# MLP first matmul, Winograd pair products: how the three partial products share the two PSUM banks of a pair

A Trainium2 kernel in Tile, reviewed for correctness before it was run.

## The reference

~~~python
import math
import jax, jax.numpy as jnp
from jax import lax
import numpy as np
D_MODEL = 1024
BATCH = 1
SEQ = 512
DEPTH = 2
N_MIXERS = 2
CHUNK = 64
A_HEADS = 8
A_DK = 128
A_DV = 128
A_CONV = 5
A_W = A_HEADS * A_DK
A_VW = A_HEADS * A_DV
A_CONV_CH = 2 * A_W + A_VW
A_IN = 2 * A_W + 2 * A_VW + 4 * A_HEADS
B_HEADS = 4
B_DK = 128
B_DV = 256
B_RANK = 16
B_TAU = 16.0
B_KW = B_HEADS * B_DK
B_VW = B_HEADS * B_DV
B_IN = 2 * B_KW + 2 * B_VW + 2 * B_RANK
D_FF = 4 * D_MODEL
DEEPNORM_ALPHA = (2 * DEPTH) ** 0.25
DEEPNORM_BETA = (8 * DEPTH) ** -0.25
LN_EPS = 1e-5
RMS_EPS = 1e-6
N_A_LAYERS = (DEPTH + 1) // 2
N_B_LAYERS = DEPTH // 2
kernel_name = "hybrid_gdn_gla_deepnorm_encoder"
F32 = jnp.float32
def _layernorm(x, g, b):
    xf = x.astype(F32)
    mu = jnp.mean(xf, axis=-1, keepdims=True)
    xc = xf - mu
    var = jnp.mean(xc * xc, axis=-1, keepdims=True)
    return (xc * lax.rsqrt(var + LN_EPS) * g.astype(F32) + b.astype(F32)).astype(x.dtype)
def _rmsnorm(x, g):
    return x * lax.rsqrt(jnp.mean(x * x, axis=-1, keepdims=True) + RMS_EPS) * g.astype(F32)
def _l2norm(x):
    return x * lax.rsqrt(jnp.sum(x * x, axis=-1, keepdims=True) + 1e-6)
def _flip(t):
    return jnp.flip(t, axis=2)
def _depthwise_conv(u, w):
    k = w.shape[0]
    return lax.conv_general_dilated(
        u, w[:, None, :], window_strides=(1,), padding=[(k // 2, k // 2)],
        dimension_numbers=("NWC", "WIO", "NWC"), feature_group_count=u.shape[-1])
def _gated_delta_chunked(q, k, v, beta, g):
    bn, h, s, dk = q.shape
    dv = v.shape[-1]
    n = s // CHUNK
    q = q.reshape(bn, h, n, CHUNK, dk)
    k = k.reshape(bn, h, n, CHUNK, dk)
    v = v.reshape(bn, h, n, CHUNK, dv)
    beta = beta.reshape(bn, h, n, CHUNK)
    gc = jnp.cumsum(g.reshape(bn, h, n, CHUNK), axis=-1)
    causal = jnp.tril(jnp.ones((CHUNK, CHUNK), bool))
    strict = jnp.tril(jnp.ones((CHUNK, CHUNK), bool), -1)
    decay_mat = jnp.exp(jnp.where(causal, gc[..., :, None] - gc[..., None, :], -jnp.inf))
    kb = k * beta[..., None]
    a_mat = jnp.where(strict, jnp.einsum('bhncd,bhnsd->bhncs', kb, k) * decay_mat, 0.0)
    lhs = a_mat + jnp.eye(CHUNK, dtype=F32)
    rhs = jnp.concatenate([v * beta[..., None], kb * jnp.exp(gc)[..., None]], axis=-1)
    sol = lax.linalg.triangular_solve(lhs, rhs, left_side=True, lower=True, unit_diagonal=True)
    u, w = sol[..., :dv], sol[..., dv:]
    qk = jnp.einsum('bhncd,bhnsd->bhncs', q, k) * decay_mat
    q_dec = q * jnp.exp(gc)[..., None]
    k_dec = k * jnp.exp(gc[..., -1:] - gc)[..., None]
    g_last = jnp.exp(gc[..., -1])
    xs = tuple(jnp.moveaxis(t, 2, 0) for t in (qk, q_dec, k_dec, u, w, g_last))
    def step(state, inp):
        qk_c, qd_c, kd_c, u_c, w_c, gl_c = inp
        v_new = u_c - jnp.einsum('bhcd,bhde->bhce', w_c, state)
        o = jnp.einsum('bhcd,bhde->bhce', qd_c, state) + jnp.einsum('bhcs,bhse->bhce', qk_c, v_new)
        state = state * gl_c[..., None, None] + jnp.einsum('bhcd,bhce->bhde', kd_c, v_new)
        return state, o
    s0 = jnp.zeros((bn, h, dk, dv), F32)
    _, o = lax.scan(step, s0, xs)
    return jnp.moveaxis(o, 0, 2).reshape(bn, h, s, dv)
def _gla_chunked(q, k, v, log_a):
    bn, h, s, dk = q.shape
    dv = v.shape[-1]
    n = s // CHUNK
    def to_chunks(t):
        return jnp.moveaxis(t.reshape(bn, h, n, CHUNK, t.shape[-1]), 2, 0)
    qc, kc, vc = to_chunks(q), to_chunks(k), to_chunks(v)
    bc = jnp.cumsum(to_chunks(log_a), axis=3)
    causal = jnp.tril(jnp.ones((CHUNK, CHUNK), bool))[:, :, None]
    def step(state, inp):
        q_c, k_c, v_c, b_c = inp
        dec = jnp.exp(jnp.where(causal, b_c[:, :, :, None, :] - b_c[:, :, None, :, :], -jnp.inf))
        scores = jnp.einsum('bhid,bhjd,bhijd->bhij', q_c, k_c, dec)
        o = jnp.einsum('bhid,bhde->bhie', q_c * jnp.exp(b_c), state) + jnp.einsum('bhij,bhje->bhie', scores, v_c)
        b_last = b_c[:, :, -1:, :]
        state = jnp.exp(b_last[:, :, 0, :])[..., None] * state + jnp.einsum(
            'bhjd,bhje->bhde', k_c * jnp.exp(b_last - b_c), v_c)
        return state, o
    s0 = jnp.zeros((bn, h, dk, dv), F32)
    _, o = lax.scan(step, s0, (qc, kc, vc, bc))
    return jnp.moveaxis(o, 0, 2).reshape(bn, h, s, dv)
def _mixer_gdn(h, w_in, conv_w, a_log, dt_bias, norm_g, w_out):
    bn, s, _ = h.shape
    proj = jnp.matmul(h, w_in).astype(F32)
    qkv = jax.nn.silu(_depthwise_conv(proj[..., :A_CONV_CH], conv_w.astype(F32)))
    z = proj[..., A_CONV_CH:A_CONV_CH + A_VW]
    ba = proj[..., A_CONV_CH + A_VW:].reshape(bn, s, 2, 2, A_HEADS)
    def heads(t, d):
        return t.reshape(bn, s, A_HEADS, d).transpose(0, 2, 1, 3)
    q = _l2norm(heads(qkv[..., :A_W], A_DK)) * (A_DK ** -0.5)
    k = _l2norm(heads(qkv[..., A_W:2 * A_W], A_DK))
    v = heads(qkv[..., 2 * A_W:], A_DV)
    beta = jax.nn.sigmoid(ba[:, :, 0]).transpose(2, 0, 3, 1)
    g = (-jnp.exp(a_log.astype(F32)) * jax.nn.softplus(ba[:, :, 1] + dt_bias.astype(F32))).transpose(2, 0, 3, 1)
    o_f = _gated_delta_chunked(q, k, v, beta[0], g[0])
    o_b = _flip(_gated_delta_chunked(_flip(q), _flip(k), _flip(v), _flip(beta[1]), _flip(g[1])))
    o = (o_f + o_b).transpose(0, 2, 1, 3)
    o = _rmsnorm(o, norm_g) * jax.nn.silu(z.reshape(bn, s, A_HEADS, A_DV))
    return jnp.matmul(o.reshape(bn, s, A_VW).astype(w_out.dtype), w_out)
def _mixer_gla(h, w_in, gate_w2, gate_b, norm_g, w_out):
    bn, s, _ = h.shape
    proj = jnp.matmul(h, w_in).astype(F32)
    def heads(t, d):
        return t.reshape(bn, s, B_HEADS, d).transpose(0, 2, 1, 3)
    q = heads(proj[..., :B_KW], B_DK) * (B_DK ** -0.5)
    k = heads(proj[..., B_KW:2 * B_KW], B_DK)
    v = heads(proj[..., 2 * B_KW:2 * B_KW + B_VW], B_DV)
    r = proj[..., 2 * B_KW + B_VW:2 * B_KW + 2 * B_VW]
    gl = proj[..., 2 * B_KW + 2 * B_VW:].reshape(bn, s, 2, B_RANK)
    gate_logit = jnp.einsum('bsnr,nrk->nbsk', gl, gate_w2.astype(F32)) + gate_b.astype(F32)[:, None, None, :]
    log_a = (jax.nn.log_sigmoid(gate_logit) / B_TAU).reshape(2, bn, s, B_HEADS, B_DK).transpose(0, 1, 3, 2, 4)
    o_f = _gla_chunked(q, k, v, log_a[0])
    o_b = _flip(_gla_chunked(_flip(q), _flip(k), _flip(v), _flip(log_a[1])))
    o = (o_f + o_b).transpose(0, 2, 1, 3)
    o = _rmsnorm(o, norm_g) * jax.nn.silu(r.reshape(bn, s, B_HEADS, B_DV))
    return jnp.matmul(o.reshape(bn, s, B_VW).astype(w_out.dtype), w_out)
def _sq_relu_mlp(h, w1, w2):
    a = jax.nn.relu(jnp.matmul(h, w1))
    return jnp.matmul(a * a, w2)
def setup_inputs(seed: int = 0) -> dict:
    key = jax.random.key(seed)
    ks = jax.random.split(key, 20)
    nrm = jax.random.normal
    x = nrm(ks[0], (BATCH, SEQ, D_MODEL), F32)
    a_w_in = nrm(ks[1], (N_A_LAYERS, D_MODEL, A_IN), F32) * D_MODEL ** -0.5
    a_conv = nrm(ks[2], (N_A_LAYERS, A_CONV, A_CONV_CH), F32) * A_CONV ** -0.5
    a_alog = jnp.log(jax.random.uniform(ks[3], (N_A_LAYERS, 2, A_HEADS), F32, 1.0, 16.0))
    dt = jnp.exp(jax.random.uniform(ks[4], (N_A_LAYERS, 2, A_HEADS), F32, math.log(1e-3), math.log(1e-1)))
    a_dt_bias = dt + jnp.log(-jnp.expm1(-dt))
    a_norm_g = 1.0 + 0.02 * nrm(ks[5], (N_A_LAYERS, A_DV), F32)
    a_w_out = nrm(ks[6], (N_A_LAYERS, A_VW, D_MODEL), F32) * (A_VW ** -0.5 * DEEPNORM_BETA)
    b_w_in = nrm(ks[7], (N_B_LAYERS, D_MODEL, B_IN), F32) * D_MODEL ** -0.5
    b_gate_w2 = nrm(ks[8], (N_B_LAYERS, 2, B_RANK, B_KW), F32) * B_RANK ** -0.5
    b_gate_b = 0.1 * nrm(ks[9], (N_B_LAYERS, 2, B_KW), F32)
    b_norm_g = 1.0 + 0.02 * nrm(ks[10], (N_B_LAYERS, B_DV), F32)
    b_w_out = nrm(ks[11], (N_B_LAYERS, B_VW, D_MODEL), F32) * (B_VW ** -0.5 * DEEPNORM_BETA)
    ln1_g = 1.0 + 0.02 * nrm(ks[12], (DEPTH, D_MODEL), F32)
    ln1_b = 0.02 * nrm(ks[13], (DEPTH, D_MODEL), F32)
    mlp_w1 = nrm(ks[14], (DEPTH, D_MODEL, D_FF), F32) * D_MODEL ** -0.5
    mlp_w2 = nrm(ks[15], (DEPTH, D_FF, D_MODEL), F32) * (D_FF ** -0.5 * DEEPNORM_BETA)
    ln2_g = 1.0 + 0.02 * nrm(ks[16], (DEPTH, D_MODEL), F32)
    ln2_b = 0.02 * nrm(ks[17], (DEPTH, D_MODEL), F32)
    return {"x": x, "a_w_in": a_w_in, "a_conv": a_conv, "a_alog": a_alog, "a_dt_bias": a_dt_bias,
            "a_norm_g": a_norm_g, "a_w_out": a_w_out, "b_w_in": b_w_in, "b_gate_w2": b_gate_w2,
            "b_gate_b": b_gate_b, "b_norm_g": b_norm_g, "b_w_out": b_w_out, "ln1_g": ln1_g,
            "ln1_b": ln1_b, "mlp_w1": mlp_w1, "mlp_w2": mlp_w2, "ln2_g": ln2_g, "ln2_b": ln2_b}
def reference(x, a_w_in, a_conv, a_alog, a_dt_bias, a_norm_g, a_w_out, b_w_in, b_gate_w2,
              b_gate_b, b_norm_g, b_w_out, ln1_g, ln1_b, mlp_w1, mlp_w2, ln2_g, ln2_b):
    for i in range(DEPTH):
        j = i // N_MIXERS
        if i % N_MIXERS == 0:
            m = _mixer_gdn(x, a_w_in[j], a_conv[j], a_alog[j], a_dt_bias[j], a_norm_g[j], a_w_out[j])
        else:
            m = _mixer_gla(x, b_w_in[j], b_gate_w2[j], b_gate_b[j], b_norm_g[j], b_w_out[j])
        x = _layernorm(DEEPNORM_ALPHA * x + m.astype(x.dtype), ln1_g[i], ln1_b[i])
        x = _layernorm(DEEPNORM_ALPHA * x + _sq_relu_mlp(x, mlp_w1[i], mlp_w2[i]).astype(x.dtype), ln2_g[i], ln2_b[i])
    return x
_drawn_inputs = setup_inputs
def setup_inputs(seed=0):
    import zlib
    import numpy as np
    out = dict(_drawn_inputs(seed))
    spreads = {}
    factors = {'a_norm_g': 8.0, 'b_gate_b': 6.308, 'b_norm_g': 8.0}
    for name, (base, spread) in spreads.items():
        noise = np.random.default_rng([zlib.crc32(name.encode()), seed]).standard_normal(out[name].shape)
        drawn = base * np.exp(spread * noise) if base else spread * noise
        out[name] = __import__('jax').numpy.asarray(drawn.astype(out[name].dtype))
    for name, factor in factors.items():
        out[name] = (out[name] * factor).astype(out[name].dtype)
    return out
~~~

## The kernel before

This version passed the check below.

Parts that the change does not touch are left out, as marked.

~~~python
import contextlib
import math
import numpy as np
import concourse.bass as bass
from concourse import mybir
from concourse.masks import make_identity
F32 = mybir.dt.float32
F32R = mybir.dt.float32r
BF16 = mybir.dt.bfloat16
F16 = mybir.dt.float16
AF = mybir.ActivationFunctionType
ALU = mybir.AluOpType
AX = mybir.AxisListType
PSUM = bass.MemoryType.PSUM
P = 128
S = 512
D = 1024
KT = D // P
NT = S // P
FF = 4096
ALPHA = 4.0 ** 0.25
LN_EPS = 1e-5
RMS_EPS = 1e-6
class Ctx:
    def __init__(self, tc, nc, pools):
# ... lines 26 to 28 left out
        self.ident = self.const.tile([P, P], F32, name="ident")
        make_identity(nc_, self.ident[:, :])
        self.bias = {}
        for i, v in enumerate((LN_EPS, RMS_EPS, -0.5 * math.log(P), 1.0 / D, -1.0 / D)):
            self.bias[v] = self.const.tile([P, 1], F32, name=f"bias{i}")
# ... lines 34 to 36 left out
        for pool, n in ((self.const, 24), (self.small, 8)):
            nc.vector.memset(pool.tile([P, n], F32, name="room", bufs=1), 0.0)
# ... lines 39 to 47 left out
    def in_order(self, engine):
# ... lines 49 to 53 left out
        for i in list(traced[start:]):
            if i.engine == engine:
                if prev is not None:
                    self.tc.add_manual_dep(
# ... lines 58 to 61 left out
    def banks(self, **bufs):
        with contextlib.ExitStack() as es:
            self.psum = {tag: es.enter_context(self.tc.tile_pool(name="ps" + tag, bufs=n, space=PSUM))
                         for tag, n in bufs.items()}
            yield
    def bank(self, shape, dt, name, tag):
        return self.psum[tag].tile(list(shape), dt, name=name, tag=tag)
    def wtile(self, name, shape, at=0):
        t = self.whl.tile([P, D + 32], F32R, name=name, tag=name)
        return t[:, at // 4:at // 4 + math.prod(shape[1:])].rearrange("p (a b) -> p a b", b=shape[-1])
    def split(self, src, shape, pool=None, by_dma=False, at=0):
# ... lines 73 to 75 left out
        else:
            pool, hi, lo, bufs = pool
            if pool:
                hi = pool.tile(shape, F32R, name=hi, tag=hi, bufs=bufs)
                lo = pool.tile(shape, F32R, name=lo, tag=lo, bufs=bufs)
# ... lines 81 to 87 left out
    def wcols(self, w, c0, n=P, pool=None, late=(), by_dma=False, at=0):
        st = self.wst.tile([P, KT, n], F32, name="wst", tag="wst")
# ... lines 90 to 94 left out
    def wrows(self, w, r0, c0, pool=None):
        st = self.wst.tile([P, 2, 512], F32, name="wst", tag="wst")
        self.dma(st, w[r0 // (2 * P), c0 // 512])
        return self.split(st, [P, 2, 512], pool)
    def mm3(self, ps, ah, al, bh, bl, start, stop, **kw):
        mm = self.nc.tensor.matmul
        mm(ps, ah, bh, start=start, stop=False, **kw)
        mm(ps, ah, bl, start=False, stop=False, **kw)
        self.last_mm = mm(ps, al, bh, start=False, stop=stop, **kw)
    def proj_cm(self, w, c0, tag, n=P, name="pj", parts=None):
        wh, wl = parts or self.wcols(w, c0, n)
        ps = self.bank([P, S], F32, name=name, tag=tag)
# ... lines 107 to 110 left out
    def proj_halves(self, specs, between=None, at={}):
        out = [self.bank([P, S], F32, name=name, tag=tag) for _, name, tag in specs]
        for hf in range(2):
            sl = slice(hf * 256, hf * 256 + 256)
            for i, (ps, ((wh, wl), _, _)) in enumerate(zip(out, specs)):
                n = wh.shape[-1]
                for k in range(KT):
                    if (hf, i, k) in at:
                        at[hf, i, k]()
                    if wl is None:
                        self.nc.tensor.matmul(ps[:n, sl], wh[:, k, :], self.xth[:, k, sl], start=k == 0, stop=False)
                        self.nc.tensor.matmul(ps[:n, sl], wh[:, k, :], self.xtl[:, k, sl], start=False, stop=k == KT - 1)
                        continue
                    self.mm3(ps[:n, sl], wh[:, k, :], wl[:, k, :], self.xth[:, k, sl], self.xtl[:, k, sl],
# ... lines 125 to 140 left out
    def new_x(self):
        self.xth = self.big.tile([P, KT, S], F32R, name="xth", tag="xth")
        self.xtl = self.big.tile([P, KT, S], F32R, name="xtl", tag="xtl")
# ... lines 144 to 155 left out
    def rsqrt(self, out, x, n, eps, times=None):
        nc = self.nc
        y = self.small.tile([P, n], F32, name="rsy", tag="rsy")
        t = self.small.tile([P, n], F32, name="rst", tag="rst")
# ... lines 160 to 164 left out
        if times is not None:
            yt = self.small.tile([P, n], F32, name="rsv", tag="rsv")
# ... lines 167 to 177 left out
    def layernorm(self, z, out, par, last=False, sums=None):
        nc = self.nc
        st = self.small.tile([P, 2, 6], F32, name="bst", tag="bst")
        mv = self.small.tile([P, 2], F32, name="bmv", tag="bmv")
        rstd = self.small.tile([P, 1], F32, name="rstd", tag="rstd")
        if sums:
            sums, junk = sums
            sq = self.small.tile([P, 2], F32, name="lnq", tag="lnq")
# ... lines 186 to 207 left out
    def norm_halves(self, z, par, s, vs, order, by_dma=None):
        nc = self.nc
        V, A = nc.vector, nc.scalar
        mv = self.small.tile([P, 2], F32, name="bmv", tag="bmv")
        tv = self.small.tile([P, 2], F32, name="lnt", tag="lnt")
        rstd = self.small.tile([P, 1], F32, name="rstd", tag="rstd")
# ... lines 214 to 227 left out
    def new_xt(self):
        self.xt = [self.big.tile([P, D], F32, name=f"xt{t}", tag=f"xt{t}") for t in range(NT)]
# ... lines 230 to 256 left out
    def out_last(self, w, ks, lhs, z, tags, par, homes=None, xtags=("tp",), ahead=None, in_ps=True):
# ... lines 258 to 262 left out
        if not in_ps:
            sums = [self.small.tile([P, 2], F32, name="lns", tag="lns") for t in range(NT)]
            stats = [[self.small.tile([P, 2], F32, name=f"lnv{q}", tag=f"lnv{q}") for q in range(2)] for t in range(NT)]
        pss = {}
        for t, hf in [(t, hf) for t in range(NT - 2) for hf in range(2)] + [(NT - 2, 0), (NT - 1, 0), (NT - 2, 1), (NT - 1, 1)]:
            sl = slice(t * P, (t + 1) * P)
            ps = pss[t, hf] = self.bank([P, 512], F32, name="ob", tag=tags[hf % len(tags)])
            if in_ps:
                nc.tensor.matmul(ps, self.ident, z[t][hf], start=True, stop=False)
            for i, k in enumerate(ks[hf]):
                ah, al = lhs(k, sl)
# ... lines 274 to 288 left out
def mlp(c, w1, w2, g, b, out=None, extra=None, room=0):
    tc, nc = c.tc, c.nc
    V, A, T = nc.vector, nc.scalar, nc.tensor
    G = 4
    GF = FF // G // P
    HF = GF // 2
    HT = S // 2
    with c.banks(pj=2, X=2, Y=2, Z=2), tc.tile_pool(name="mlp", bufs=2) as pool:
# ... lines 297 to 299 left out
        RING = {"ah": ("ah", "al", 2), "w2": ("w2h", "w2l", 3), "raw": ("w2r", "w2r", 8)}
        def ring(name):
            return (pool, *RING[name])
        def gap(n):
            if n:
                V.memset(pool.tile([P, n // 4], F32, name="gap", tag=f"gap{n}", bufs=1), 0.0)
# ... lines 306 to 309 left out
        def raw():
            return pool.tile([P, 2, 512], F32, name="w2r", tag="w2r", bufs=8)
        def load(gi, i, j, where=None):
            for q in range(2):
                blocks[i, j, q] = t = where.tile([P, 2, 512], F32, name="wst", tag="wst") if where else raw()
# ... lines 315 to 335 left out
        def new_h():
            return [pool.tile([P, HF, S], F32, name="h", tag="h", bufs=3) for _ in range(2)]
        def x_blocks(xa):
            lh, rh = slice(0, HT), slice(HT, S)
            k0, k1 = slice(0, KT // 2), slice(KT // 2, KT)
            def parts_of(k, t):
                return c.xth[:, k, t], c.xtl[:, k, t]
            def whole(k, t):
                f = raw().rearrange("p a (b t) -> p (a b) t", t=HT)
                hi, lo = parts_of(k, t)
                V.tensor_tensor(f, hi.bitcast(F32), lo.bitcast(F32), ALU.add)
                return f
            with tc.issue_after(c.last_lo.ins):
                f11, f12, f21, f22 = whole(k0, lh), whole(k1, lh), whole(k0, rh), whole(k1, rh)
            yield
            V.tensor_tensor(f22, f22, f21, ALU.subtract)
            V.tensor_tensor(f21, f11, f21, ALU.subtract)
            V.scalar_tensor_tensor(f11, f22, -1.0, f11, ALU.mult, ALU.subtract)
            V.scalar_tensor_tensor(f12, f12, -1.0, f11, ALU.mult, ALU.subtract)
            yield
            xa.update({1: parts_of(k0, lh), 2: parts_of(k1, lh), 4: parts_of(k1, rh)})
            gap(96)
            for i, f in ((5, f22), (6, f11), (7, f21), (3, f12)):
                xa[i] = c.split(f, [P, KT // 2, HT], pool=(pool, f"xh{i}", f"xl{i}", 1))
            yield
        class Pair:
            def __init__(self, gi, p):
                self.gi, self.p = gi, p
                self.t = []
                for j in range(2):
                    t = c.wst.tile([P, KT, P], F32, name="wst", tag="wst")
                    c.dma(t, w1[gi * GF + 2 * p + j])
                    self.t.append(t)
            def prepare(self):
                (t0, t1), h = self.t, KT // 2
                plus = lambda a, b: V.tensor_tensor(a, a, b, ALU.add)
                w12 = c.split(t0, [P, KT, P], at=64)
                plus(t0[:, :h, :], t1[:, :h, :])
                plus(t1[:, :h, :], t1[:, h:, :])
                plus(t0[:, h:, :], t0[:, :h, :])
                w5 = [c.wtile(n, [P, KT, P], 64) for n in ("wh", "wl")]
                A.copy(w5[0][:, :h, :], t0[:, :h, :])
                V.tensor_tensor(w5[1][:, :h, :], t0[:, :h, :], w5[0][:, :h, :].bitcast(F32), ALU.subtract)
                plus(t0[:, :h, :], t1[:, h:, :])
                plus(t0[:, h:, :], t1[:, h:, :])
                lo, hi = slice(0, h), slice(h, KT)
                self.w = {1: (w12, lo), 2: (w12, hi), 5: (w5, lo)}
            def late(self, j, products):
                w = c.split(self.t[j], [P, KT, P], at=64)
                self.w.update({products[0]: (w, slice(0, KT // 2)), products[1]: (w, slice(KT // 2, KT))})
            def mm(self, ps, i, new=True):
                (wh, wl), sl = self.w[i]
                wh, wl = wh[:, sl, :], wl[:, sl, :]
                xh, xl = xa[i]
                for k in range(KT // 2):
                    c.mm3(ps, wh[:, k, :], wl[:, k, :], xh[:, k, :], xl[:, k, :], new and k == 0, k == KT // 2 - 1,
                          skip_group_check=True)
            def products(self, h):
                f = 2 * self.p
                h0, h1 = [h[f // HF][:, (f + j) % HF, :] for j in range(2)]
                l, r = slice(0, HT), slice(HT, S)
                x, yz = c.bank([P, 2, HT], F32, name="fx", tag="pj"), c.bank([P, 2, HT], F32, name="fyz", tag="pj")
                X, Z, Y = x[:, 0, :], yz[:, 0, :], yz[:, 1, :]
                self.mm(X, 1)
                A.copy(h0[:, l], X)
                yield
                self.mm(Z, 2)
                with tc.high_priority(offset=200):
                    V.tensor_tensor(h0[:, l], h0[:, l], Z, ALU.add)
                yield
                self.mm(X, 6, False)
                A.copy(h1[:, l], X)
                yield
                self.mm(Y, 5, False)
                A.copy(h1[:, r], Y)
                yield
                self.mm(X, 7, False)
                with tc.high_priority(offset=200):
                    V.tensor_tensor(h1[:, r], h1[:, r], X, ALU.add)
                yield
                self.mm(Y, 3, False)
                with tc.high_priority(offset=200):
                    V.tensor_tensor(h1[:, l], h1[:, l], Y, ALU.add)
                A.activation(h1, h1, AF.Relu, scale=-1.0)
                A.activation(h1, h1, AF.Square)
                yield
                self.mm(X, 4, False)
                A.activation(h0[:, l], h0[:, l], AF.Relu)
                A.activation(h0[:, r], X, AF.Relu)
                A.activation(h0, h0, AF.Square)
                yield
        def feature(gi, f, h, parts=None):
            act(c.proj_cm(w1, (gi * GF + f) * P, "pj", parts=parts), h[f // HF][:, f % HF, :])
        def pair(src, where="ah"):
            return c.split(src, [P, HF, HT], pool=ring(where))
        def add(t, hf, ps, op=ALU.add):
            xs = c.xh(t)[hf]
            if (t, hf) not in touched:
                touched.add((t, hf))
                V.scalar_tensor_tensor(xs, xs, ALPHA, ps, ALU.mult, op)
            else:
                V.tensor_tensor(xs, xs, ps, op)
        def quarters(h):
            return [h[j][:, :, HT * i:HT * i + HT] for i in range(2) for j in range(2)]
        def banks(tag):
            return [c.bank([P, 512], F32, name="p" + tag, tag=tag) for _ in range(2)]
        def chunks(bk, a, i, new, by_tile=False, behind=None):
            if i not in parts:
                split(i)
            ws = parts.pop(i)
            order = [(q, j) for j in range(2) for q in range(2)] if by_tile else [(q, j) for q in range(2) for j in range(2)]
            for q, j in order:
                wh, wl = ws[q]
                sl = slice(j * P, (j + 1) * P)
                for k in (2 * q, 2 * q + 1):
                    c.mm3(bk[j], a[0][:, k, sl], a[1][:, k, sl], wh[:, k % 2, :], wl[:, k % 2, :],
                          new and k == 0, k == HF - 1, skip_group_check=True)
                if behind and j != q:
                    behind()
                yield
        def product(*args):
            for _ in chunks(*args):
                pass
        def second(gi, h, a):
            a11, a12, a21, a22 = quarters(h)
            tags = "ZX" if gi + 2 == G else "XZ"
            X, Y, Z = banks(tags[0]), banks("Y"), None
# ... lines 463 to 478 left out
            for i, nx, t, hf, op, more in steps:
                if i == 2:
                    Z = banks(tags[1])
# ... lines 482 to 492 left out
        def last(gi, h, a):
            homes = {i: (pool, f"xh{k}", f"xl{k}", 1) for i, k in ((5, 3), (2, 7), (6, 6), (7, 3), (4, 7))}
            homes[3] = ring("raw")
            wide = lambda dt: pool.tile([P, HF, S], dt, name="h", tag="h", bufs=3)
            a11, a12, a21, a22 = quarters(h)
            sums = [c.small.tile([P, 2], F32, name="lns", tag="lns") for t in range(NT)]
            stats = [[c.small.tile([P, 2], F32, name=f"lnv{q}", tag=f"lnv{q}") for q in range(2)] for t in range(NT)]
            par, wide_par = [], []
            for src, tag in ((g, "xh5"), (b, "xl5")):
                t = pool.tile([P, 2, 512], F32, name="ln", tag=tag, bufs=1)
# ... lines 503 to 507 left out
            ET = mybir.EngineType
# ... lines 509 to 511 left out
            def full(t, hf, ps, sign=1.0, junk=None):
                xs = c.xh(t)[hf]
                s = sums[t][:, hf:hf + 1]
                V.scalar_tensor_tensor(xs, ps, sign, xs, ALU.mult, ALU.add, accum_out=s)
                if junk is not False:
                    square(t, hf, junk or ps)
            def square(t, hf, junk):
# ... lines 519 to 527 left out
            def turn():
                if out is None:
                    t = todo.pop(0)
                    c.xpose(t, c.xt[t], ("pj", "Z"))
            todo = [0, 1]
            X, Y, Z = banks("X"), banks("Y"), banks("Z")
# ... lines 534 to 553 left out
            for j in range(2):
                full(j, 0, Z[j], 1.0, False)
            product(X, a6, 6, False)
            t = wide(F32R)
            split(4, homes[4], (None, t[:, 0:2, :], t[:, 2:4, :], None))
# ... lines 559 to 561 left out
            for j in range(2):
                add(j, 1, X[j], ALU.subtract)
            product(Y, a3, 3, False, True)
            orders.close()
            full(0, 1, Y[0], -1.0)
            a4 = pair(a22)
            c.late = c.halves
            full(1, 1, Y[1], -1.0)
            product(X, a7, 7, False, True)
            norm(0)
            for j in range(2):
                full(2 + j, 1, X[j], -1.0, Y[j])
            norm(1)
            second_normed = c.normed
            product(X, a4, 4, False, True, turn)
            for j in range(2):
                full(2 + j, 0, X[j])
# ... lines 579 to 591 left out
        specs = [(c.ahead[f] if f < len(c.ahead) else c.wcols(w1, f * P, pool=ring("ah") if f == 3 else None, at=64,
                                                                 late=() if out is None else (c.last_hi, c.last_lo)),
                  "pj", ("pj", "pj", "X", "X")[f]) for f in range(4)]
        for f, ps in enumerate(c.proj_halves(specs)):
            act(ps, h[0][:, f, :])
# ... lines 597 to 614 left out
        if extra:
            extra(lambda: pool.tile([P, P], F32, name="tmp", tag="tmp", bufs=2))
# ... lines 617 to 654 left out
def sel_masks(c, pool, tmp):
# ... lines 656 to 658 left out
    for w in (1, 2, 4, 8, 16, 32, 64, 128):
# ... lines 660 to 667 left out
        if w != 2:
            m = pool.tile([P, P], mybir.dt.uint8, name=f"mu{w}", tag=f"mu{w}", bufs=1)
# ... lines 670 to 677 left out
B_H, B_DV = 4, 256
class GlaConst:
    def __init__(self, c, pool, gate_b, norm_g, tmp):
        nc = c.nc
        self.masks = sel_masks(c, pool, tmp)
        self.gb = pool.tile([P, 2, B_H], F32, name="gb", bufs=1)
        nc.gpsimd.dma_start(self.gb, gate_b.rearrange("n (h p) -> p n h", p=P), allow_slow_non_contiguous=True)
        self.ngb = pool.tile([P, 2, B_H], F32, name="ngb", bufs=1)
        nc.gpsimd.tensor_scalar(self.ngb, self.gb, -1.0, None, ALU.mult)
        self.gcol = pool.tile([P, B_DV // P], F32, name="gcol", bufs=1)
        nc.gpsimd.dma_start(self.gcol, norm_g.rearrange("(i p) -> p i", p=P), allow_slow_non_contiguous=True)
def gla(c, gc, w_in, gate_w2, w_out, ln_g, ln_b, w_next):
    tc, nc = c.tc, c.nc
    H = B_H
    with c.banks(ac=2, tp=2, pj=4), tc.tile_pool(name="gla", bufs=2) as pool:
        oth = pool.tile([P, KT, S], F32R, name="oth", tag="oth", bufs=1)
        otl = pool.tile([P, KT, S], F32R, name="otl", tag="otl", bufs=1)
        gst = c.wst.tile([P, KT, 32], F32, name="gst", tag="wst")
        w_in, w_vr, w_g = w_in
        c.dma(gst, w_g)
        specs = [(c.side_by_side(gst, 32), "gps", "ac")]
        specs += [(c.wcols(w_in, c0, late=late, by_dma=True, at=64), nm, "pj")
                  for i, (c0, nm, late) in enumerate(((0, "pjq", c.late), (H * P, "pjk", c.normed)))]
        R = slice(0, 32), slice(32, 64), slice(64, 96)
        w2f = c.wst.tile([96, 2, S], F32, name="w2f", tag="wst")
# ... lines 703 to 705 left out
        w2r = [pool.tile([96, S], F32R, name=f"w2r{d}", bufs=1) for d in range(2)]
        with c.in_order(mybir.EngineType.PE):
            gps, *qk0 = c.proj_halves(specs, at={(0, 2, 4 * j): lambda t=2 + j: c.xpose(t, c.xt[t], ("tp", "pj")) for j in range(2)})
        glr = []
        for d in range(2):
# ... lines 711 to 713 left out
        for d in range(2):
            g = pool.tile([96, S], F32R, name=f"glr{d}", bufs=1)
# ... lines 716 to 719 left out
        par = c.load_ln(ln_g, ln_b, lambda i: pool.tile([P, 512], F32, name=f"ln{i}", bufs=1))
# ... lines 721 to 725 left out
        with c.in_order(mybir.EngineType.PE):
            list(heads[0].qk(qk0))
            done = [heads[0].gates(d) for d in range(2)]
            def stream():
                for h in range(H):
                    yield from heads[h].vr({} if h else dict(zip((2, 3), done)))
                    yield from heads[h + 1].qk() if h + 1 < H else c.out_pieces(w_out, early, lhs, z, "pj")
            work = stream()
            def behind(n):
# ... lines 735 to 753 left out
        c.new_x()
        c.out_last(w_out, [list(range(KT // 2, KT))] * 2, lhs, z, ("pj",), par,
                   [(pool, "oah", "oal", 1), (pool, "v", "sr", 2), (pool, "F", "F", 2), (pool, "v", "sr", 2)],
                   ahead=lambda: c.take_ahead(w_next, 3), in_ps=False)
class GlaHead:
    def __init__(self, c, pool, h, w_in, consts, masks, oth, otl):
        self.c, self.pool, self.h, (self.w_in, self.w_vr) = c, pool, h, w_in
        self.consts, self.masks, self.oth, self.otl = consts, masks, oth, otl
    def t2(self, name, bufs=2):
        return self.pool.tile([P, S], F32, name=name, tag=name, bufs=bufs)
    def gates(self, d):
        c, h = self.c, self.h
        V, A = c.nc.vector, c.nc.scalar
        glr, w2r, gb, ngb, _ = self.consts
        if d == 0:
            self.F = self.pool.tile([P, 2, S], F32, name="F", tag="F", bufs=2)
# ... lines 770 to 779 left out
    def qk(self, ps=None):
        c, h = self.c, self.h
        A = c.nc.scalar
        self.q, self.k = self.t2("q"), self.t2("k")
        for i, (t, nm) in enumerate(((self.q, "pjq"), (self.k, "pjk"))):
            if ps is None:
                wh, wl = c.wcols(self.w_in, (i * B_H + h) * P)
                bk = c.bank([P, S], F32, name=nm, tag="pj")
                for k in range(KT):
                    c.mm3(bk, wh[:, k, :], wl[:, k, :], c.xth[:, k, :], c.xtl[:, k, :], k == 0, k == KT - 1)
# ... lines 790 to 800 left out
    def vr(self, late):
        c, h, pool = self.c, self.h, self.pool
        A = c.nc.scalar
        self.v = pool.tile([P, NT, B_DV], F32, name="v", tag="v", bufs=2)
        self.sr = pool.tile([P, NT, B_DV], F32, name="sr", tag="sr", bufs=2)
        ps = None
        for q in range(KT // 2):
            st = c.wst.tile([P, 2, 2 * B_DV], F32, name="wst", tag="wst")
# ... lines 809 to 811 left out
            if ps is None:
                ps = [c.bank([P, 2 * B_DV], F32, name="pjv", tag="pj") for _ in range(NT)]
            for t in range(NT):
                sl = slice(t * P, (t + 1) * P)
# ... lines 816 to 824 left out
    def levels(self):
        c, pool, q, k = self.c, self.pool, self.q, self.k
        V, A, T = c.nc.vector, c.nc.scalar, c.nc.tensor
        t2 = self.t2
        F = self.F
        self.E = E = pool.tile([P, 2, S], F32, name="E", tag="E", bufs=1)
        c.nc.gpsimd.memset(E, 1.0)
        self.sc = sc = pool.tile([P, NT, P], F32, name="sc", tag="sc", bufs=2)
# ... lines 833 to 873 left out
    def states(self, behind, level):
        c, pool, q, k, v, sc = self.c, self.pool, self.q, self.k, self.v, self.sc
        V, A, T = c.nc.vector, c.nc.scalar, c.nc.tensor
        t2 = self.t2
        F, E = self.F, self.E
# ... lines 879 to 888 left out
        for d in range(2):
# ... lines 890 to 893 left out
            o = pool.tile([P, NT, P], F32, name=f"kdt{d}", tag=f"kdt{d}", bufs=1)
# ... lines 895 to 898 left out
        for i in range(NT - 1):
            for d in range(2):
# ... lines 901 to 905 left out
                nw = pool.tile([P, B_DV], F32, name=f"st{d}", tag=f"st{d}", bufs=3)
# ... lines 907 to 912 left out
        self.ss = c.small.tile([P, NT], F32, name="ss", tag="ss")
        self.ob = {}
        for n in (1, 2, 0, 3):
# ... lines 916 to 919 left out
            ops = c.bank([P, B_DV], F32, name="op", tag=("ac", "tp")[n % 2])
            mm = [(sc[:, n, :], v[:, n, :])] + [(qd[d][:, sl], states[d][n]) for d in range(2) if n in states[d]]
            for i, (l, r) in enumerate(mm):
                T.matmul(ops, l, r, start=i == 0, stop=i == len(mm) - 1)
            o = pool.tile([P, B_DV], F32, name="o", tag="o", bufs=4)
            A.copy(o, ops)
            sq = pool.tile([P, B_DV], F32, name="sq", tag="sq", bufs=1)
            A.activation(sq, o, AF.Square, scale=float(B_DV) ** -0.5, accum_out=self.ss[:, n:n + 1])
            self.ob[n] = o
    def norm(self):
        c, h = self.c, self.h
        V, A, T = c.nc.vector, c.nc.scalar, c.nc.tensor
        gcol = self.consts[-1]
        rs = c.small.tile([P, NT], F32, name="rs", tag="rs")
# ... lines 934 to 944 left out
A_H = 8
NEG = -1e30
class GdnConst:
    def __init__(self, c, pool, dram, w_in, w_g, a_log, dt_bias, conv_w, norm_g, x):
        self.c, self.pool, self.dram = c, pool, dram
        nc = c.nc
        G, V = nc.gpsimd, nc.vector
        M = 4 * A_H
        st = c.wst.tile([P, KT, M], F32, name="bst", tag="wst")
        k0 = c.wst.tile([P, KT, P], F32, name="wst", tag="wst")
# ... lines 955 to 964 left out
        cw = pool.tile([120, P], F32, name="cw0", tag="cf", bufs=2)
        c.dma(cw, conv_w.rearrange("k (t p) -> (k t) p", p=P))
        bia = pool.tile([P, 2 * A_H], F32, name="bia", bufs=1)
        coef = pool.tile([P, M], F32, name="coef", bufs=1)
        c.dma(bia, dt_bias.rearrange("d h -> (d h)").partition_broadcast(P))
        c.dma(coef[:, 2 * A_H:], a_log.rearrange("d h -> (d h)").partition_broadcast(P))
        self.cum = [pool.tile([P, P], F32, name=f"cum{d}", tag="vn", bufs=9) for d in range(2)]
        for d in range(2):
            self.tri(self.cum[d], d, False, 1.0, 0.0)
        self.ones = pool.tile([P, P], F32, name="ones", tag="vn", bufs=9)
        V.memset(self.ones, 1.0)
        self.pz = {}
        for s in (4, 8, 16, 32, 64):
            self.pz[s] = pool.tile([P, 2 * NT, P], F16, name=f"pz{s}", bufs=1)
            V.memset(self.pz[s], 0.0)
        self.gates(st, k0, bia, coef, cw)
        self.ng = pool.tile([P, 1], F32, name="ng", bufs=1)
        nc.sync.dma_start(self.ng, norm_g.unsqueeze(1), allow_slow_non_contiguous=True)
        self.masks()
    def tri(self, t, d, strict, keep, drop):
        G = self.c.nc.gpsimd
# ... lines 986 to 988 left out
    def masks(self):
        c, pool = self.c, self.pool
        G = c.nc.gpsimd
        self.idh = pool.tile([P, P], F16, name="idh", bufs=1)
        G.tensor_copy(self.idh, c.ident)
        self.nd = pool.tile([P, P], F32, name="nd", bufs=1)
        G.tensor_scalar(self.nd, c.ident, -1.0, 1.0, ALU.mult, ALU.add)
        self.same4 = pool.tile([P, P], F16, name="same4", bufs=1)
        self.off = {}
        prev = None
        for w in (4, 8, 16, 32):
            f = pool.tile([P, P], F32, name="blk", tag="cf", bufs=2)
# ... lines 1001 to 1008 left out
            else:
                m = pool.tile([P, NT, P], F16, name=f"off{w // 2}", bufs=1)
# ... lines 1011 to 1014 left out
        ic = pool.tile([P, P // 4, 4], F32, name="ic", tag="cf", bufs=2)
# ... lines 1016 to 1020 left out
        self.ic = pool.tile([P, 4], F16, name="icc", bufs=1)
        G.tensor_copy(self.ic, ic[:, 0, :])
        sf = pool.tile([4, 2, P], F32, name="self", tag="E", bufs=2)
# ... lines 1024 to 1028 left out
        self.after = later = pool.tile([P, 2, P], F32, name="later", bufs=1)
        for d in range(2):
            self.tri(later[:, d, :], d, False, 0.0, NEG)
        self.later = self.dram.tile([P, 2, NT, P], F32, name="laterd", bufs=1)
        with c.tc.issue_after(made.ins):
# ... lines 1034 to 1040 left out
    def gates(self, st, k0, bia, coef, cw):
        c, pool = self.c, self.pool
        nc = c.nc
        G, V = nc.gpsimd, nc.vector
        M = 4 * A_H
# ... lines 1046 to 1058 left out
        self.sum2 = pool.tile([2 * M, M], F32, name="sum2", bufs=1)
        iv = c.ident[:2 * M, :2 * M].rearrange("p (d s r) -> p d s r", s=2, r=16)
        V.tensor_tensor(self.sum2.rearrange("p (d r) -> p d r", r=16), iv[:, :, 0, :], iv[:, :, 1, :], ALU.add)
        with c.in_order(mybir.EngineType.PE):
            idle = c.bank([P, NT, P], F32, name="idle", tag="pj")
            for i in range(20):
                nc.tensor.transpose(idle[:, i % NT, :], c.ident, c.ident)
# ... lines 1066 to 1073 left out
            self.k0 = c.bank([P, S], F32, name="pjk", tag="ac")
            mm = nc.tensor.matmul
            def keys(t):
                for k in range(2 * t, 2 * t + 2):
                    for i, (w, r) in enumerate(((kh, c.xth), (kh, c.xtl), (kl, c.xth))):
                        c.last_mm = mm(self.k0, w[:, k, :], r[:, k, :], start=i == k == 0, stop=i == 2 and k == KT - 1)
            def small(t):
                for k in range(2 * t, 2 * t + 2):
                    mm(ps[:2 * M, :], gw[:, k, :], c.xth[:, k, :], start=k == 0, stop=False)
                    mm(ps[:2 * M, :], gw[:, k, :], c.xtl[:, k, :], start=False, stop=k == KT - 1)
            for f, t in ((keys, 0), (keys, 1), (small, 0), (small, 1), (keys, 2), (small, 2), (keys, 3), (small, 3)):
                f(t)
            cwp = c.bank([P, P], F32, name="cwp", tag="pj")
            nc.tensor.transpose(cwp[:, :120], cw, c.ident[:120, :120])
        self.cw = pool.tile([P, 5, 24], F32, name="cw", bufs=1)
# ... lines 1089 to 1091 left out
        yr = pool.tile([2 * M, S], F32, name="yr", tag="E", bufs=2)
# ... lines 1093 to 1096 left out
        def row(name, tag=None, bufs=1):
            return pool.tile([P, NT, M], F32, name=name, tag=tag or name, bufs=bufs)
# ... lines 1099 to 1121 left out
    def sums(self):
        c, pool, y = self.c, self.pool, self.y
        nc = c.nc
        V = nc.vector
# ... lines 1126 to 1131 left out
        self.gc = pool.tile([P, NT, 2, 8], F32, name="gc", bufs=1)
        self.tot = pool.tile([P, NT, 2, 8], F32, name="tot", bufs=1)
# ... lines 1134 to 1136 left out
        self.lg = pool.tile([P, NT, 2, 8], F32, name="lg", bufs=1)
        self.tg = pool.tile([P, NT, 2, 8], F32, name="tg", bufs=1)
        V.tensor_tensor(self.lg, self.lnb, self.gc, ALU.subtract)
        V.tensor_tensor(self.tg, self.lg, self.tot, ALU.add)
        self.egl = pool.tile([P, NT, 2, 8], F32, name="egl", bufs=1)
        nc.scalar.activation(self.egl, self.tot, AF.Exp)
def gdn(c, w_in, conv_w, a_log, dt_bias, norm_g, w_out, ln_g, ln_b, x, xt, w_next):
    tc, nc = c.tc, c.nc
    w_in, w_g = w_in
    with c.banks(ch=2, pj=3, tp=1, ac=2), tc.tile_pool(name="gdn", bufs=1) as pool, \
            tc.tile_pool(name="gdr", bufs=1, space=bass.MemoryType.DRAM) as dram:
        g = GdnConst(c, pool, dram, w_in, w_g, a_log, dt_bias, conv_w, norm_g, xt)
        hi = [c.big.tile([P, 2, S], F32R, name=f"oh{t}", tag=f"xt{t}") for t in range(NT)]
        lo = [pool.tile([P, 2, S], F32R, name="ol", tag="ol", bufs=NT) for t in range(NT)]
# ... lines 1151 to 1156 left out
        def load_z(hf):
            if hf:
                tl = pool.tile([P, NT, S], F32, name="z", tag="sil", bufs=3)
            else:
                tl = heads[-1].next.kq
                more = [heads[-1].t2("kt", 3).rearrange("p n i -> p (n i)"),
                        pool.tile([P, 2, S], F32, name="qd", tag="qd", bufs=2)[:, 0, :]]
# ... lines 1164 to 1171 left out
        for i in range(A_H + 2):
# ... lines 1173 to 1179 left out
            if i >= A_H:
                load_z(i - A_H)
                run(c.out_pieces(w_out, early, lhs, z, "pj", (i - A_H,), 1))
            if old:
                run(old.finish(done))
        par = c.load_ln(ln_g, ln_b, lambda j: pool.tile([P, S], F32, name="lnp", tag=("ath", "atl", "a4", "Xd")[j]))
        c.new_x()
        c.new_xt()
        c.out_last(w_out, [[6, 7]] * 2, lhs, z, ("pj", "ac"), par,
                   [(pool, "oah", "oal", 1), (pool, "ol", "ol", NT)], ahead=lambda: c.take_ahead(w_next, 3))
class GdnHead:
    def __init__(self, c, pool, g, h, w_in, ohi, olo):
        self.c, self.pool, self.g, self.h, self.w_in, self.ohi, self.olo = c, pool, g, h, w_in, ohi, olo
    def t2(self, name, bufs, dt=F32):
        return self.pool.tile([P, NT, P], dt, name=name, tag=name, bufs=bufs)
    def t8(self, name, bufs):
        return self.pool.tile([P, 2 * NT, P], F16, name=name, tag=name, bufs=bufs)
# ... lines 1197 to 1210 left out
    def new_tile(self):
        self.sil = self.pool.tile([P, 4, S], F32, name="sil", tag="sil", bufs=3)
# ... lines 1213 to 1216 left out
    def project(self, done):
        c, pool, g, h = self.c, self.pool, self.g, self.h
        A = c.nc.scalar
# ... lines 1220 to 1222 left out
        for i, ci in enumerate((A_H + h, h, 2 * A_H + h, 3 * A_H + h)):
            if h == 0 and i == 0:
                ps = g.k0
            else:
                with g.then() if h == 0 else contextlib.nullcontext():
                    wh, wl = c.wcols(self.w_in, ci * P)
                ps = c.bank([P, S], F32, name="pj" + "kqvz"[i], tag="pj")
                for k in range(KT):
                    c.mm3(ps, wh[:, k, :], wl[:, k, :], c.xth[:, k, :], c.xtl[:, k, :], k == 0, k == KT - 1)
# ... lines 1232 to 1249 left out
            if i == 1:
                self.e = pool.tile([P, 2, NT, P], F32, name="E", tag="E", bufs=2)
# ... lines 1252 to 1260 left out
    def rows(self, done):
        c, pool, g, h = self.c, self.pool, self.g, self.h
        V, A, T = c.nc.vector, c.nc.scalar, c.nc.tensor
        kq = self.kq
        ssp = c.small.tile([P, 2, NT], F32, name="ssp", tag="ssp")
        junk = pool.tile([P, P], F32, name="junk", tag="junk", bufs=2)
# ... lines 1267 to 1276 left out
        lnr = c.small.tile([P, 2, NT], F32, name="lnr", tag="lnr")
        A.activation(lnr, ssp, AF.Ln, bias=c.bias[RMS_EPS])
        rdn = c.small.tile([P, 2, NT], F32, name="rw", tag="rw")
        rw = rdn.rearrange("p d n -> p n d")
        self.cj = cj = c.small.tile([P, NT, 2], F32, name="cj", tag="cj")
        lnk = lnr[:, 0, :].unsqueeze(2).to_broadcast([P, NT, 2])
        V.scalar_tensor_tensor(rw, lnk, -0.5, g.gc[:, :, :, h], ALU.mult, ALU.add)
        self.qd = pool.tile([P, 2, NT, P], F32, name="qd", tag="qd", bufs=2)
# ... lines 1285 to 1289 left out
        pos = c.small.tile([P, NT, 2], F32, name="neg", tag="neg")
        A.activation(pos, rw, AF.Exp)
        kds = c.small.tile([P, NT, 2], F32, name="kds", tag="kds")
        V.scalar_tensor_tensor(kds, lnk, -0.5, g.tg[:, :, :, h], ALU.mult, ALU.add)
        A.activation(kds, kds, AF.Exp)
        self.fq = c.small.tile([P, NT], F32, name="fq", tag="fq")
        self.fq2 = c.small.tile([P, NT], F32, name="c0", tag="c0")
# ... lines 1297 to 1302 left out
    def spread(self, rdn):
# ... lines 1304 to 1306 left out
        rt = pool.tile([2 * NT, P], F32, name="rt", tag="rt", bufs=2)
        c.nc.scalar.copy(rt, rtp)
        row = g.dram.tile([2 * NT, P], F32, name="row", tag="row", bufs=3)
# ... lines 1310 to 1313 left out
    def turn_rows(self, rw):
        c, V, g = self.c, self.c.nc.vector, self.g
        g.sel = [self.pool.tile([4, P], F32R, name=f"sel{d}", tag="vn", bufs=9) for d in range(2)]
        rs = c.small.tile([P, NT, 4], F32R, name="rsp", tag="rsp")
# ... lines 1318 to 1325 left out
        self.rt = self.pool.tile([4, S], F32R, name="rt0", tag="on", bufs=2)
# ... lines 1327 to 1341 left out
    def solve(self, done):
        c, pool, g, h = self.c, self.pool, self.g, self.h
        V, A, T = c.nc.vector, c.nc.scalar, c.nc.tensor
        U = 2 * NT
# ... lines 1346 to 1374 left out
        for it in range(3):
# ... lines 1376 to 1379 left out
            nd = pool.tile([P, U, 4], F16, name="dc", tag="dc", bufs=2)
# ... lines 1381 to 1456 left out
        for d in range(2):
            us = dirs[d]
            ps = self.bank("nw")
            for n in range(NT):
                u = d * NT + n
                T.matmul(ps[:, n, :], ath[:, u, :], dd[:, u, :], start=True, stop=False)
                T.matmul(ps[:, n, :], atl[:, u, :], dd[:, u, :], start=False, stop=True)
            V.scalar_tensor_tensor(rr[:, us, :], ps, -1.0, dd[:, us, :], ALU.mult, ALU.subtract)
        yield 0.9, 0.0
# ... lines 1466 to 1476 left out
        self.xf = pool.tile([P, U, P], F32, name="xf", tag="xf", bufs=1)
# ... lines 1478 to 1486 left out
    def recur(self, done):
        c, pool, g, h = self.c, self.pool, self.g, self.h
        V, A, T = c.nc.vector, c.nc.scalar, c.nc.tensor
# ... lines 1490 to 1497 left out
        for step in range(NT):
# ... lines 1499 to 1505 left out
            if step:
                m1 = both("m1", lambda d: (self.kc(ns[d]), cur[d]))
                for d, n in enumerate(ns):
                    rhs[d] = pool.tile([P, P], F32, name="r", tag="r", bufs=3)
# ... lines 1510 to 1513 left out
            for d, n in enumerate(ns):
                states[d][n] = cur[d]
                if step < NT - 1:
                    vds[d] = pool.tile([P, P], F32, name="vd", tag="vd", bufs=3)
                    A.mul(vds[d], m2[:, d, :], self.kds[:, n, d:d + 1])
            for d, n in enumerate(ns):
                vn = pool.tile([P, P], F32, name="vn", tag="vn", bufs=9)
# ... lines 1521 to 1523 left out
            if step < NT - 1:
                m3 = both("m3", lambda d: (self.kt[:, ns[d], :], vds[d]))
                for d, n in enumerate(ns):
                    sn = pool.tile([P, P], F32, name="sn", tag="sn", bufs=10)
# ... lines 1528 to 1534 left out
        for n in (1, 2, 0, 3):
            mm = [(self.qke[d][:, n, :], vns[d][n]) for d in range(2)]
            mm += [(self.qd[:, d, n, :], states[d][n]) for d in range(2) if states[d][n] is not None]
            for i, (l, r) in enumerate(mm):
                T.matmul(op[:, n, :], l, r, start=i == 0, stop=i == len(mm) - 1)
            if n == 2:
                yield 1.8, 0.0
        done.add(("op", h))
    def finish(self, done):
        c, pool, g, op = self.c, self.pool, self.g, self.op
        V, A, T = c.nc.vector, c.nc.scalar, c.nc.tensor
        ss = c.small.tile([P, NT], F32, name="oss", tag="ss")
        junk = pool.tile([P, P], F32, name="junk", tag="junk", bufs=2)
        for n in range(NT):
            A.activation(junk, op[:, n, :], AF.Square, accum_out=ss[:, n:n + 1])
        rs_ = c.small.tile([P, NT], F32, name="ors", tag="rs")
# ... lines 1551 to 1559 left out
        p = pool.tile([P, S], F32, name="p", tag="on", bufs=2)
# ... lines 1561 to 1593 left out
_INS = ["x", "a_w_in", "a_conv", "a_alog", "a_dt_bias", "a_norm_g", "a_w_out", "b_w_in", "b_gate_w2",
        "b_gate_b", "b_norm_g", "b_w_out", "ln1_g", "ln1_b", "mlp_w1", "mlp_w2", "ln2_g", "ln2_b"]
def body(tc, nc, a, out):
    with contextlib.ExitStack() as es:
        def pool(name, bufs, **kw):
            return es.enter_context(tc.tile_pool(name=name, bufs=bufs, **kw))
# ... lines 1600 to 1603 left out
        with tc.tile_pool(name="gcst", bufs=1) as gp:
# ... lines 1605 to 1609 left out
def kernel(**inputs):
    import concourse.bacc as bacc
    import concourse.tile as tile
    from concourse.bass_utils import run_bass_kernel_spmd
    nc = bacc.Bacc("TRN2", target_bir_lowering=False, num_devices=1, dynamic_dma_scratch_size=4096)
    arrays, aps = {}, {}
    for name, v in packed({name: np.asarray(inputs[name]) for name in _INS}).items():
        v = np.ascontiguousarray(v)
        arrays[f"in_{name}"] = v
        aps[name] = nc.dram_tensor(f"in_{name}", v.shape, mybir.dt.from_np(v.dtype), kind="ExternalInput").ap()
    out = nc.dram_tensor("out_0", (1, S, D), F32, kind="ExternalOutput").ap()
# ... lines 1621 to 1625 left out
~~~

## The change

Each pair of feature blocks forms its seven block products in two PSUM banks of tag `pj`, using three half-bank accumulators X, Y and Z. The change puts Z beside X and gives Y a bank of its own, so the second bank is first needed at the fourth product and not at the second. The next pair can then run its first three products in one free bank while the previous pair's X is still being evacuated. The start flags move with the halves: X opens its bank for X and Z, and Y opens its own.

~~~diff
--- before.py
+++ after.py
@@ -393,21 +393,21 @@
             def products(self, h):
                 f = 2 * self.p
                 h0, h1 = [h[f // HF][:, (f + j) % HF, :] for j in range(2)]
                 l, r = slice(0, HT), slice(HT, S)
-                x, yz = c.bank([P, 2, HT], F32, name="fx", tag="pj"), c.bank([P, 2, HT], F32, name="fyz", tag="pj")
-                X, Z, Y = x[:, 0, :], yz[:, 0, :], yz[:, 1, :]
+                xz, y = c.bank([P, 2, HT], F32, name="fxz", tag="pj"), c.bank([P, 2, HT], F32, name="fy", tag="pj")
+                X, Z, Y = xz[:, 0, :], xz[:, 1, :], y[:, 0, :]
                 self.mm(X, 1)
                 A.copy(h0[:, l], X)
                 yield
-                self.mm(Z, 2)
+                self.mm(Z, 2, False)
                 with tc.high_priority(offset=200):
                     V.tensor_tensor(h0[:, l], h0[:, l], Z, ALU.add)
                 yield
                 self.mm(X, 6, False)
                 A.copy(h1[:, l], X)
                 yield
-                self.mm(Y, 5, False)
+                self.mm(Y, 5)
                 A.copy(h1[:, r], Y)
                 yield
                 self.mm(X, 7, False)
                 with tc.high_priority(offset=200):
~~~

## The check

The check is the build for the chip, then a run in the instruction-level simulator with its race detector on. The run must end, and the outputs must be finite and agree with the reference within bounds. The ways it can end:

A. it passes
B. a data race: two accesses to the same memory (SBUF, PSUM or DRAM) that nothing orders, a PSUM bank conflict among them
C. a semaphore race: a wait that different increments can meet, or an increment or clear that is not ordered with a wait and can change what the wait sees
D. deadlock or hang: instructions wait on each other for ever, whether the build finds the cycle, the simulator stops, or the run times out
E. NaN or inf turns up in an output or on the way
F. wrong values: finite, but they differ from the reference by more than the check allows
G. a read of memory that was never written or still holds another tile's data, or an access out of bounds
H. the build refuses the kernel: no space, an operand or instruction that the hardware rules do not allow, or a check of the builder such as low-precision accumulation
I. the chip stops the program with an error

## The review, before the run

**Written-bits (most at risk).** `mm` sets start only for `new and k == 0`. A bank tile `[P, 2, HT]` of F32 is 2 × 256 × 4 = 2048 bytes, exactly one bank, and the outputs cover all 128 partitions. By the Trainium skill's page "PSUM — Partial Sum Buffer", a starting matmul clears the bits of the whole bank in every quadrant it writes, and a later non-starting matmul overwrites where a bit is clear.

Trace of the new order:
- `self.mm(X, 1)` starts, clears all 512 columns of `xz` and sets the bits of columns 0–255.
- `self.mm(Z, 2, False)` finds columns 256–511 clear. Its first matmul overwrites and sets them; the remaining 11 (4 values of k × 3, less one) add.
- `self.mm(X, 6, False)` finds X's bits still set and adds, giving P1+P6.
- `self.mm(Y, 5)` starts in `y`, a different bank, so it cannot clear X's bits.
- Products 7 and 4 add to X, and product 3 adds to Y.

A start on Z would have cleared X's bits and lost P1 at product 6; the `False` prevents that. Without a start on Y, stale bits from the bank's previous tile would have been added to; the default `new=True` prevents that. The old code used the same idiom, with Z opening the bank and Y joining without a start, and it passed. The simulator therefore handles it.

**Values.** The X sequence is 1, 6, 7, 4, the Y sequence is 5, 3, and Z is 2 alone. The copies and adds into `h0` and `h1` are unchanged and read the same names. The arithmetic is the same as before.

**Bank sharing between engines.** Places that put a read next to a PE write in the same bank include:
- `A.copy(h0[:, l], X)` is followed by product 2 into Z.
- `V.tensor_tensor(h0[:, l], h0[:, l], Z, ALU.add)` is followed by product 6 into X.
- `A.copy(h1[:, l], X)` is followed by product 7, which overlaps X exactly.

The first two touch disjoint columns, so an address-only tracker would leave a collision. The framework orders accesses to one tensor by bank. The old code already needed that: DVE's read of Z and product 5's write of Y shared `yz` with disjoint columns. The cost is a PE wait, not a race. ACT's read of X and DVE's read of Z in one bank are ordered through `h0[:, l]`, which the copy writes and the add reads. Product 6 waits for DVE's read of Z before ACT reads X again.

**Slots and deadlock.** `pj=2`, with X, Y and Z at two each, makes eight banks, as before. The tiles of consecutive pairs are first written in the order xz1, y1, xz2, y2, the same order as the `bank` calls. xz2 takes the slot of y1, which is free after product 3 and its DVE add. y2 needs xz1's slot, which is free after product 4 and `A.activation(h0[:, r], X, AF.Relu)`. Both precede it in the code, so no wait points forward. The first three products of a pair need one bank where two were needed from the second product on, so pressure falls. The added edges (product 2 after ACT's copy, product 6 after DVE's add) also point backward in program order. The callers of `products` are not shown. The visible uses of `pj` (`proj_halves`, `feature`, `turn`) give no sign of another tile being first written between xz and y.

**Unwritten reads.** `y[:, 1, :]` is never written and never read. The old code left `x[:, 1, :]` in the same state. Z is read only after its 12 matmuls.

**Build.** Shapes, dtypes and tag are unchanged. `skip_group_check=True` covers the interleaved groups. SBUF allocation is untouched.

The place that deserves the least trust is product 2 without a start, together with the same-bank ACT and DVE reads around it. Both are closed by the old Z/Y arrangement, which relied on the same two rules.

Chances: A 93%, B 2%, C 0.5%, D 2%, E 0.5%, F 1%, G 0.5%, H 0.4%, I 0.1%.

Forecast: A

## The result

The version passed the check.

## An earlier try

An earlier version of this change read memory that it had not written, or went out of bounds:

~~~text
RuntimeError: Attempt to read data for psum tensor fy_6160 (id: 405) accessed memory that's potentially conflicting with
  - pj_6007 (line 68, 
~~~

From that version to this one:

~~~diff
--- before.py
+++ after.py
@@ -393,26 +393,26 @@
             def products(self, h):
                 f = 2 * self.p
                 h0, h1 = [h[f // HF][:, (f + j) % HF, :] for j in range(2)]
                 l, r = slice(0, HT), slice(HT, S)
                 xz, y = c.bank([P, 2, HT], F32, name="fxz", tag="pj"), c.bank([P, 2, HT], F32, name="fy", tag="pj")
                 X, Z, Y = xz[:, 0, :], xz[:, 1, :], y[:, 0, :]
                 self.mm(X, 1)
                 A.copy(h0[:, l], X)
                 yield
-                self.mm(Z, 2)
+                self.mm(Z, 2, False)
                 with tc.high_priority(offset=200):
                     V.tensor_tensor(h0[:, l], h0[:, l], Z, ALU.add)
                 yield
                 self.mm(X, 6, False)
                 A.copy(h1[:, l], X)
                 yield
-                self.mm(Y, 5, False)
+                self.mm(Y, 5)
                 A.copy(h1[:, r], Y)
                 yield
                 self.mm(X, 7, False)
                 with tc.high_priority(offset=200):
                     V.tensor_tensor(h1[:, r], h1[:, r], X, ALU.add)
                 yield
                 self.mm(Y, 3, False)
                 with tc.high_priority(offset=200):
                     V.tensor_tensor(h1[:, l], h1[:, l], Y, ALU.add)
~~~

## Which parts matter

Each of these was run through the same check:

- the change without its part at lines 397 to 398 (from `x, yz = c.bank([P, 2, HT], F32, name="fx", tag="pj"), c.bank([P, 2, HT`) of the kernel before: read memory that it had not written, or went out of bounds ("RuntimeError: Attempt to read data for psum tensor fyz_6160 (id: 405) accessed memory that's potentially conflicting with /   - pj_6007 (line 68, ")
- the change without its part at lines 402 to 402 (from `self.mm(Z, 2)`) of the kernel before: gave wrong values ("output 0 (1, 512, 1024): relative error 5.396e-01 (under 2e-2 is asked for); farthest at (0, 337, 49): -1.4656671285629272 for 1.7618622779846191")
- the change without its part at lines 409 to 409 (from `self.mm(Y, 5, False)`) of the kernel before: read memory that it had not written, or went out of bounds ("RuntimeError: Attempt to read data for psum tensor fy_6160 (id: 405) accessed memory that's potentially conflicting with /   - pj_6007 (line 68, ")

## Why

Each PSUM bank that a pair uses is opened by exactly one starting matmul, the first one written into that bank. Nothing starts in the bank again while a partial sum is open there. `mm` passes start only for `new and k == 0`, so the default `new=True` opens a bank and `False` joins one.

**Z beside X.** One `[P, 2, HT]` F32 tile is 2 × 256 × 4 = 2048 bytes per partition, a whole bank.
- `self.mm(X, 1)` clears the written-bits of all 512 columns and sets those of columns 0–255.
- `self.mm(Z, 2, False)` finds columns 256–511 clear. Its first matmul overwrites them and the other eleven add.
- `self.mm(X, 6, False)` finds X's bits still set, so X holds P1+P6.

The slip here is a start on Z. It clears X's bits but not its data, so product 6 overwrites P1. `h0[:, l]` is unaffected, because it takes P1 and P2 by separate reads. The other three quarters of the pair, `h1[:, l]`, `h1[:, r]` and `h0[:, r]`, lose P1. The run without the part at line 402 made this slip: it ended with "relative error 5.396e-01 (under 2e-2 is asked for)", and the text shown contains no complaint about PSUM.

**Y in its own bank.** `self.mm(Y, 5)` is the first write to `y`, so it must start. X's start in the other bank does nothing for it. Without a start, the matmul adds wherever an earlier user of the slot left a bit set, and so reads that tile's bytes. The run without the part at line 409 was refused: "Attempt to read data for psum tensor fy_6160 (id: 405) accessed memory that's potentially conflicting with" `pj_6007`.

The run without lines 397 to 398 shows the same rule on the old layout with the new flags. There Z is the first write to `yz` and has no start; the refusal names `fyz_6160`. Layout and flags therefore have to change together.

**The earlier try.** It moved the halves and kept both old flags, so it held both slips. It stopped at the refusal on `fy_6160`. Correcting only Y's flag would have left the Z slip, which is the run without line 402.

**Reads and writes in one bank.** With nothing to order them, product 2 could write Z while `A.copy(h0[:, l], X)` reads X, and product 6 could write X while `V.tensor_tensor(h0[:, l], h0[:, l], Z, ALU.add)` reads Z. The columns are disjoint, so ordering by bank is what keeps the engines apart. The version passed with the race detector on. An unordered version of these accesses was not run.

**Slots.** If the callers, which are not shown, run one pair after the other, the tiles of two pairs are first written in the order `xz`, `y`, `xz`, `y`, and the last reads that free a slot come earlier in the code. The build and the run ended, so no wait closed a cycle.

**What the evidence does not settle.** The message, as far as it is printed, does not name the instruction that read. That it was product 5's accumulation is inferred: line 409's flag alone brings the refusal back. Whether the new sharing saves time is not shown by any run.

## On a chip

The pass rests on the simulator's written-bits; the Trainium skill's page "PSUM — Partial Sum Buffer" measured the same rule on trn2: a starting matmul clears the bits of the whole 2 KiB bank in each quadrant it writes, and leaves the data outside its own output as it was. By that page the chip raises no error for a misplaced start flag, so the missing start on Y, which the simulator refused, would there end in wrong numbers. Nothing shown was run on a chip, so its timing and any gain from the freed bank stay open.

## The review in hindsight

The forecast was right. The step that decided it was tracing the written-bits bank by bank: "A start on Z would have cleared X's bits and lost P1 at product 6; the `False` prevents that." The run without line 402 confirms it with wrong values.

The review also named the second slip: "Without a start on Y, stale bits from the bank's previous tile would have been added to". The run without line 409 fits that mechanism. The review did not say how that slip would surface in this check, which is a refused read of another tile's bytes and not a value error.

It leaned on the old code, where Z opened the bank and Y joined it, as evidence that the idiom works in this simulator. That was sound, since the old version had passed. The slot and bank-ordering arguments agree with the pass, but no run shown tests either of them separately.

## What to carry to other kernels

When accumulators move between PSUM banks, write down for each bank, and each 32-partition quadrant of it, which matmul touches it first. Unless the region was zeroed beforehand and no matmul there starts, that one must start, and no other may start there while a partial sum in that bank and quadrant is still to be added to.

The two slips looked different in these simulator runs. A start too many gave finite wrong values, and a start too few was refused as a read of another tile's bytes. Moving the layout without the flags, or the flags without the layout, failed in the runs above.
